# A change to a kernel

A Trainium2 kernel in Tile. Each change is traced through the code before it is run; then its result is given, and at the end why.

## The inputs

From the reference program:

~~~python
D_MODEL = 1024
BATCH = 1
SEQ = 512
DEPTH = 1
GRID_W = 64
CTX_LEN = 256
RET_HEADS = 4
RET_QK = 128
RET_V = 256
RET_CHUNK = 128
RET_ROPE_BASE = 10000.0
MLA_HEADS = 8
MLA_NOPE = 64
MLA_ROPE = 32
MLA_V = 64
MLA_Q_RANK = 384
MLA_KV_RANK = 256
ROPE_BASE = 10000.0
Q_BLOCK = 128
D_FF = -(-8 * D_MODEL // (3 * 256)) * 256
IN_SPLITS = (RET_HEADS * RET_QK, RET_HEADS * RET_QK, RET_HEADS * RET_V, RET_HEADS * RET_V,
             MLA_Q_RANK, MLA_KV_RANK, MLA_ROPE, D_MODEL, D_MODEL)
IN_WIDTH = sum(IN_SPLITS)
LN_EPS = 1e-5
RMS_EPS = 1e-6
kernel_name = 'hybrid_retention_mla_prefix_dit_block'
_drawn_inputs = setup_inputs
def setup_inputs(seed: int = 0) -> dict:
    key = jax.random.key(seed)
    ks = jax.random.split(key, 22)
    f32 = jnp.float32
    beta = (8.0 * DEPTH) ** -0.25
    def nrm(k, shape, scale):
        return jax.random.normal(k, shape, f32) * scale
    dec0 = jnp.log(jnp.exp2(5.0 + jnp.arange(RET_HEADS, dtype=f32)) - 1.0)
    return {
        'x': nrm(ks[0], (BATCH, SEQ, D_MODEL), 1.0),
        'c': nrm(ks[1], (BATCH, D_MODEL), 1.0),
        'ctx': nrm(ks[2], (BATCH, CTX_LEN, D_MODEL), 1.0),
        'c_ctx': nrm(ks[3], (D_MODEL,), 1.0),
        'w_ada': nrm(ks[4], (DEPTH, D_MODEL, 6 * D_MODEL), D_MODEL ** -0.5),
        'b_ada': nrm(ks[5], (DEPTH, 6 * D_MODEL), 0.02),
        'w_in': nrm(ks[6], (DEPTH, D_MODEL, IN_WIDTH), D_MODEL ** -0.5),
        'ret_decay_f': dec0 + nrm(ks[7], (DEPTH, RET_HEADS), 0.1),
        'ret_decay_b': dec0 + nrm(ks[8], (DEPTH, RET_HEADS), 0.1),
        'w_ret_o': nrm(ks[9], (DEPTH, RET_HEADS * RET_V, D_MODEL), beta * (RET_HEADS * RET_V) ** -0.5),
        'mla_q_norm': 1.0 + nrm(ks[10], (DEPTH, MLA_Q_RANK), 0.02),
        'w_uq': nrm(ks[11], (DEPTH, MLA_Q_RANK, MLA_HEADS * (MLA_NOPE + MLA_ROPE)), MLA_Q_RANK ** -0.5),
        'mla_kv_norm': 1.0 + nrm(ks[12], (DEPTH, MLA_KV_RANK), 0.02),
        'w_ukv': nrm(ks[13], (DEPTH, MLA_KV_RANK, MLA_HEADS * (MLA_NOPE + MLA_V)), MLA_KV_RANK ** -0.5),
        'w_mla_o': nrm(ks[14], (DEPTH, MLA_HEADS * MLA_V, D_MODEL), beta * (MLA_HEADS * MLA_V) ** -0.5),
        'w_out': nrm(ks[15], (DEPTH, D_MODEL, D_MODEL), beta * D_MODEL ** -0.5),
        'ln1_g': 1.0 + nrm(ks[16], (DEPTH, D_MODEL), 0.02),
        'ln1_b': nrm(ks[17], (DEPTH, D_MODEL), 0.02),
        'w_gu': nrm(ks[18], (DEPTH, D_MODEL, 2 * D_FF), D_MODEL ** -0.5),
        'w_down': nrm(ks[19], (DEPTH, D_FF, D_MODEL), beta * D_FF ** -0.5),
        'ln2_g': 1.0 + nrm(ks[20], (DEPTH, D_MODEL), 0.02),
        'ln2_b': nrm(ks[21], (DEPTH, D_MODEL), 0.02),
    }
def setup_inputs(seed=0):
    import zlib
    import numpy as np
    out = dict(_drawn_inputs(seed))
    spreads = {}
    factors = {'ctx': 3.847,
     'b_ada': 3.48,
     'mla_q_norm': 8.0,
     'w_uq': 4.912,
     'mla_kv_norm': 8.0,
     'ln1_g': 2.773,
     'ln1_b': 2.757,
     'ln2_g': 2.942,
     'ln2_b': 2.748}
    for name, (base, spread) in spreads.items():
        noise = np.random.default_rng([zlib.crc32(name.encode()), seed]).standard_normal(out[name].shape)
        drawn = base * np.exp(spread * noise) if base else spread * noise
        out[name] = __import__('jax').numpy.asarray(drawn.astype(out[name].dtype))
    for name, factor in factors.items():
        out[name] = (out[name] * factor).astype(out[name].dtype)
    return out
~~~

## The kernel

This version passes the check below. Parts that the changes do not touch are left out, as marked.

~~~python
import math
from contextlib import ExitStack
import numpy as np
import concourse.bass as bass
import concourse.tile as tile
from concourse import mybir
from concourse.masks import make_identity
from concourse._compat import with_exitstack
F32 = mybir.dt.float32
F32R = mybir.dt.float32r
BF16 = mybir.dt.bfloat16
AF = mybir.ActivationFunctionType
ALU = mybir.AluOpType
AX = mybir.AxisListType
PSUM = bass.MemoryType.PSUM
DRAM = bass.MemoryType.DRAM
P = 128
D = 1024
KT = D // P
NL = 512
NC = 256
NA = NL + NC
NTL = NL // P
NTA = NA // P
HR = 4
HM = 8
QR = 384
KVR = 256
DFF = 2816
FT = DFF // P
ALPHA = 2.0 ** 0.25
LN_EPS = 1e-5
RMS_EPS = 1e-6
KS = 128 ** -0.5
SSC = 96 ** -0.5
NPG = 37
NEARLY = 2
NLATE = 4
EG = "acg"
LNK = 1
MV = ((0, 4, 4, 4), (0, 0, 0, 0))
MODK = 1
MR = (2, 2, 2, 2, 1, 1, 0, 0)
KN = 4
RM = (0, 0, 1, 2, 3)
NFW = 1
MG = (0, 0, 0, 0, 1, 1, 2, 2)
QF = 1
KF = 2
LOOK = 2
VH = HM * 65
@with_exitstack
def block(ctx: ExitStack, tc: tile.TileContext, xc, xtok, crow, wada, bada, w_rg, w_rv, w_rqk, w_kv, w_dq,
          w_gr, w_gm, w_ro, dec, ncol, w_qk, w_v, w_mo, w_out, lnrow, w_gu, w_dn, rtab, ktab, qtab, out):
    nc = tc.nc
    V, S, G, T = nc.vector, nc.scalar, nc.gpsimd, nc.tensor
    const = ctx.enter_context(tc.tile_pool(name="const", bufs=1))
    wraw = ctx.enter_context(tc.tile_pool(name="wraw", bufs=3))
    whl = ctx.enter_context(tc.tile_pool(name="whl", bufs=3))
    pgp = ctx.enter_context(tc.tile_pool(name="pg", bufs=NPG))
    hpp = ctx.enter_context(tc.tile_pool(name="hp", bufs=6))
    smp = ctx.enter_context(tc.tile_pool(name="sm", bufs=8))
    drp = ctx.enter_context(tc.tile_pool(name="dr", bufs=1, space=DRAM))
    psb = ctx.enter_context(tc.tile_pool(name="psb", bufs=2, space=PSUM))
    pss = ctx.enter_context(tc.tile_pool(name="pss", bufs=4, space=PSUM))
    uid = [0]
    def nm(s):
        uid[0] += 1
        return f"{s}{uid[0]}"
    def page(shape, dt=F32, n="pg"):
        return pgp.tile(shape, dt, tag="pg", name=nm(n))
    def half(shape, dt=F32, n="hp"):
        return hpp.tile(shape, dt, tag="hp", name=nm(n))
    def small(w, n="sm"):
        return smp.tile([P, w], F32, tag=f"s{w}", name=nm(n))
    def bank(n="ps"):
        return pss.tile([P, 512], F32, tag="ps", name=nm(n))
    def big(n="pb"):
        return psb.tile([P, 2, 512], F32, tag="pb", name=nm(n))
    def split(h, l, src):
        S.copy(h, src)
        V.tensor_tensor(l, src, h.bitcast(F32), ALU.subtract)
    def load(ap, n):
        t = wraw.tile([P, 1024], F32, tag="wr", name=nm("wr"))
        nc.sync.dma_start(t[:, :n], ap)
        return t
    def weight(ap, n=1024):
        r = load(ap, n)
        w = whl.tile([P, 2, 1024], F32R, tag="w", name=nm("w"))
        split(w[:, 0, :n], w[:, 1, :n], r[:, :n])
        return w
    def mm3(o, st, mv, start, stop):
        T.matmul(o, st[0], mv[0], start=start, stop=False)
        T.matmul(o, st[0], mv[1], start=False, stop=False)
        T.matmul(o, st[1], mv[0], start=False, stop=stop)
    scB = [page([P, 1024], n="scB")]
    nc.sync.dma_start(scB[0], crow[0].partition_broadcast(P))
    warm = const.tile([P, 1], F32, name="warm")
    G.memset(warm, 0.0)
    S.activation(warm, warm, AF.Silu)
    S.activation(scB[0], scB[0], AF.Silu)
    bcol = const.tile([P, 48], F32, name="bcol")
    nc.scalar.dma_start(bcol, bada)
    ident = const.tile([P, P], F32, name="ident")
    make_identity(nc, ident)
    ada = const.tile([P, 48], F32, name="ada")
    adac = const.tile([P, 16], F32, name="adac")
    ncols = const.tile([P, 21], F32, name="ncols")
    qn = ncols[:, 0:3]
    kvn = ncols[:, 3:5]
    mhalf = const.tile([P, 8], F32, name="mhalf")
    G.memset(mhalf, -0.5)
    lg = const.tile([P, 8], F32, name="lg")
    nlg = const.tile([P, 8], F32, name="nlg")
    junk = const.tile([P, 1024], BF16, name="junk")
    junka = const.tile([P, QR], BF16, name="junka")
    def dot(b, raw, vec, acc):
        V.scalar_tensor_tensor(junk, raw, 1.0, vec, ALU.mult, ALU.mult, accum_out=acc[:, b:b + 1])
    hL = []
    hC = []
    ablk = []
    sg = [page([P, 2, 512], n="sg") for _ in range(4)]
    rgp = [bank("rg") for _ in range(4)]
    for _ in range(2):
        b2 = big("rgb")
        rgp += [b2[:, 0, :], b2[:, 1, :]]
    for ft in range(KT):
        bs = page([P, 1024], n="ada_s")
        bh = page([P, 1024], n="ada_h")
        nc.sync.dma_start(bs, wada[8 + ft])
        nc.sync.dma_start(bh, wada[ft])
        ablk.append((bs, bh))
        dot(8 + ft, bs, scB[0], ada)
        dot(ft, bh, scB[0], ada)
        V.tensor_scalar(ada[:, 8 + ft:9 + ft], ada[:, 8 + ft:9 + ft], bcol[:, 8 + ft:9 + ft], 1.0, ALU.add, ALU.add)
        V.tensor_scalar(ada[:, ft:ft + 1], ada[:, ft:ft + 1], bcol[:, ft:ft + 1], None, ALU.add)
        xr = load(xc[ft][:, :NL], NL)
        h = page([P, 2, NL], F32R, "hL")
        hL.append(h)
        S.activation(h[:, 0], xr[:, :NL], AF.Identity, bias=ada[:, ft:ft + 1], scale=ada[:, 8 + ft:9 + ft])
        hf = half([P, NL], n="hf")
        V.tensor_scalar(hf, xr[:, :NL], ada[:, 8 + ft:9 + ft], ada[:, ft:ft + 1], ALU.mult, ALU.add)
        V.tensor_tensor(h[:, 1], hf, h[:, 0].bitcast(F32), ALU.subtract)
        w = weight(w_rg[ft])
        for n in range(8):
            c = slice(n * P, (n + 1) * P)
            mm3(rgp[n], (w[:, 0, c], w[:, 1, c]), (h[:, 0], h[:, 1]), ft == 0, ft == KT - 1)
    for n in range(8):
        S.activation(sg[n // 2][:, n % 2], rgp[n], AF.Silu)
    def silu_row(i):
        t = page([P, 1024], n="sc")
        nc.scalar.dma_start(t, crow[i].partition_broadcast(P))
        S.activation(t, t, AF.Silu)
        return t
    scBc = silu_row(1)
    nc.scalar.dma_start(ncols, ncol)
    def context():
        for ft in range(KT):
            bs, bh = ablk[ft]
            dot(8 + ft, bs, scBc, adac)
            dot(ft, bh, scBc, adac)
            V.tensor_scalar(adac[:, 8 + ft:9 + ft], adac[:, 8 + ft:9 + ft], bcol[:, 8 + ft:9 + ft], 1.0, ALU.add, ALU.add)
            V.tensor_scalar(adac[:, ft:ft + 1], adac[:, ft:ft + 1], bcol[:, ft:ft + 1], None, ALU.add)
            xh = half([P, 2, NC], n="xc")
            xr, hf = xh[:, 0], xh[:, 1]
            nc.scalar.dma_start(xr, xc[ft][:, NL:])
            if ft % 2 == 0:
                hC.append(page([P, 2, 2, NC], F32R, "hC"))
            h = hC[-1][:, ft % 2]
            S.activation(h[:, 0], xr, AF.Identity, bias=adac[:, ft:ft + 1], scale=adac[:, 8 + ft:9 + ft])
            V.tensor_scalar(hf, xr, adac[:, 8 + ft:9 + ft], adac[:, ft:ft + 1], ALU.mult, ALU.add)
            V.tensor_tensor(h[:, 1], hf, h[:, 0].bitcast(F32), ALU.subtract)
    def lat(k):
        return hL[k][:, 0], hL[k][:, 1]
    def con(k):
        return hC[k // 2][:, k % 2, 0], hC[k // 2][:, k % 2, 1]
    def tok(k, t):
        a = lat(k) if t < NTL else con(k)
        c = slice((t % NTL) * P, (t % NTL + 1) * P)
        return a[0][:, c], a[1][:, c]
    rt = []
    def decay_setup():
        u8 = small(8)
        d8 = half([P, 8], n="d8")
        nc.scalar.dma_start(d8, dec.partition_broadcast(P))
        V.scalar_tensor_tensor(u8, d8, -1.0, d8, ALU.mult, ALU.min)
        S.activation(u8, u8, AF.Exp)
        s8 = small(8)
        V.tensor_scalar(s8, u8, 2.0, None, ALU.add)
        V.reciprocal(s8, s8)
        V.tensor_tensor(s8, s8, u8, ALU.mult)
        q8 = small(8)
        V.tensor_tensor(q8, s8, s8, ALU.mult)
        V.tensor_scalar(lg, q8, 1.0 / 19, 1.0 / 17, ALU.mult, ALU.add)
        for n in (15, 13, 11, 9, 7, 5, 3, 1):
            V.tensor_tensor(lg, lg, q8, ALU.mult)
            V.tensor_scalar(lg, lg, 1.0 / n, None, ALU.add)
        V.tensor_tensor(lg, lg, s8, ALU.mult)
        V.tensor_scalar(d8, d8, 0.0, None, ALU.min)
        V.scalar_tensor_tensor(lg, lg, -2.0, d8, ALU.mult, ALU.add)
        V.tensor_scalar(nlg, lg, -1.0, None, ALU.mult)
        rt.append(page([P, 2, NL], n="rtab"))
        nc.scalar.dma_start(rt[0], rtab)
    def ramp(n, step, base, chan):
        t = page([P, n], n="ramp")
        G.iota(t, [[step, n]], base=base, channel_multiplier=chan, allow_small_or_imprecise_dtypes=True)
        return t
    def decay(h):
        dl = page([P, 896], n="dl")
        d = ramp(896, 1, -384, -1)
        S.activation(dl, d, AF.Exp, scale=lg[:, h:h + 1])
        S.activation(d, d, AF.Exp, scale=nlg[:, 4 + h:5 + h])
        V.tensor_tensor(dl, dl, d, ALU.min)
        V.tensor_tensor(dl[:, 384:512], dl[:, 384:512], ident, ALU.add)
        dc = page([P, 640], n="dc")
        d = ramp(640, 1, 128, -1)
        S.activation(dc, d, AF.Exp, scale=lg[:, h:h + 1])
        d = ramp(640, -1, 640, 1)
        S.activation(d, d, AF.Exp, scale=lg[:, 4 + h:5 + h])
        V.tensor_tensor(dc, dc, d, ALU.add)
        dec_t[h] = dl, dc
    dec_t = [None] * HR
    def feat(w, base=0, step=P, ktn=KT):
        def st(k):
            c = slice(base + k * step, base + k * step + P)
            return w[:, 0, c], w[:, 1, c]
        return st
    def feat_mm(o, st, mv, ktn=KT):
        for k in range(ktn):
            mm3(o, st(k), mv(k), k == 0, k == ktn - 1)
    rv = [None] * HR
    def values(p, first=()):
        for h in (2 * p, 2 * p + 1):
            rv[h] = [page([P, 2, 2, 256], F32R, "rv") for _ in range(3)]
        acc = [bank("rva") for _ in range(4)]
        b2 = big("rvb")
        acc += [b2[:, 0, :], b2[:, 1, :]]
        for c in range(4):
            w = first[c] if c < len(first) else weight(w_rv[p, c])
            modulation(MV[p][c], True)
            for ts in (range(4), range(4, NTA)):
                for k in (2 * c, 2 * c + 1):
                    ws = slice((k % 2) * 512, (k % 2 + 1) * 512)
                    for t in ts:
                        mm3(acc[t], tok(k, t), (w[:, 0, ws], w[:, 1, ws]), k == 0, k == KT - 1)
        for t in range(NTA):
            for j in range(2):
                d = rv[2 * p + j][t // 2][:, t % 2]
                split(d[:, 0], d[:, 1], acc[t][:, j * 256:(j + 1) * 256])
    def rope(ps, dst):
        t1 = half([P, NL], n="ro1")
        t2 = half([P, NL], n="ro2")
        V.tensor_tensor(t1, ps, rt[0][:, 0], ALU.mult)
        V.tensor_tensor(t2[0:64], ps[64:128], rt[0][0:64, 1], ALU.mult)
        V.tensor_tensor(t2[64:128], ps[0:64], rt[0][64:128, 1], ALU.mult)
        V.tensor_tensor(t1, t1, t2, ALU.add)
        split(dst[:, 0], dst[:, 1], t1)
    rq = [None] * HR
    rk = [None] * HR
    rkc = [None] * HR
    def qk(h, other=iter(())):
        w = weight(w_rqk[h])
        ps = bank("rq")
        feat_mm(ps, feat(w), lat)
        next(other, 0)
        rq[h] = page([P, 2, NL], F32R, "rq")
        rope(ps, rq[h])
        next(other, 0)
        w = weight(w_rqk[4 + h])
        ps = bank("rk")
        feat_mm(ps, feat(w), lat)
        next(other, 0)
        rk[h] = page([P, 2, NL], F32R, "rk")
        rope(ps, rk[h])
        next(other, 0)
        pc = bank("rkc")
        feat_mm(pc[:, :NC], feat(w), con)
        if h % 2 == 0:
            rkc[h] = page([P, 2, 2, NC], F32R, "rkc")
            rkc[h + 1] = rkc[h][:, 1]
            rkc[h] = rkc[h][:, 0]
        split(rkc[h][:, 0], rkc[h][:, 1], pc[:, :NC])
        for _ in other:
            pass
    rns = [None] * HR
    def attend(h):
        dl, dc = dec_t[h]
        acc = [big("av"), big("av")]
# ... lines 289 to 309 left out
        mv = smp.tile([P, NTL, 2], F32, tag="mv", name=nm("mv"))
# ... lines 311 to 314 left out
        rs = small(4)
# ... lines 316 to 321 left out
    def gate(h):
        rn = rns[h]
        for v in range(2):
            pt = bank("rt")
            for t in range(NTL):
                T.transpose(pt[:, t * P:(t + 1) * P], rn[:, t, v * P:(v + 1) * P], ident)
            V.tensor_tensor(sg[h][:, v], pt, sg[h][:, v], ALU.mult)
    def rsq(dst, src, scale, eps):
        n = dst.shape[1]
        G.tensor_scalar(dst, src, scale, eps, ALU.mult, ALU.add)
        G.tensor_tensor(dst, dst, mhalf[:, :n], ALU.pow)
    def q_low_rank():
        acc = [bank("dqa") for _ in range(4)]
# ... lines 335 to 348 left out
    def q_features(dn):
        dq = [page([P, 2, NL], F32R, "dq") for _ in range(3)]
        for f in range(3):
            ps = bank("ptd")
            for t in range(NTL):
                T.transpose(ps[:, t * P:(t + 1) * P], dn[t // 2][:, t % 2, f * P:(f + 1) * P], ident)
            S.activation(dq[f][:, 0], ps, AF.Copy, scale=qn[:, f:f + 1])
            V.scalar_tensor_tensor(dq[f][:, 1], ps, qn[:, f:f + 1], dq[f][:, 0].bitcast(F32), ALU.mult, ALU.subtract)
        return dq
# ... lines 358 to 360 left out
        acc = [x for _ in range(2) for b2 in (big("kvb"),) for x in (b2[:, 0], b2[:, 1])]
# ... lines 362 to 396 left out
    def kv_features(ckl, ckc, kr):
# ... lines 398 to 405 left out
        pc = bank("ptc")
# ... lines 407 to 413 left out
        k4 = page([P, 2, NL], F32R, "k4")
        k4c = page([P, 2, NC], F32R, "k4c")
        for d, t0, n in ((k4, 0, NTL), (k4c, NTL, 2)):
            ps = bank("ptr")
            for t in range(n):
                T.transpose(ps[:, t * P:(t + 1) * P], kr[:, t0 + t].rearrange("p a b -> p (a b)"), ident)
            split(d[:, 0], d[:, 1], ps[:, :n * P])
        return ck, cc, k4, k4c
    gr = [None] * 4
    gm = [None] * 4
    def gates(src, dst, n):
        if n % 2 == 0:
            dst[n // 2] = page([P, 2, NL], n="gate")
        w = weight(src[n])
        ps = bank("gt")
        feat_mm(ps, feat(w), lat)
        S.activation(dst[n // 2][:, n % 2], ps, AF.Sigmoid)
    mods = list(range(16, 48))
    def modulation(n, paged=False):
        for _ in range(n):
            if mods:
                b = mods.pop(0)
                if paged:
                    r = page([P, 1024], n="ada_m")
                    nc.sync.dma_start(r, wada[b])
                else:
                    r = load(wada[b], 1024)
                dot(b, r, scB[0], ada)
    def run(g):
        for _ in g:
            pass
    for n in range(6):
        gates(w_gr, gr, n)
    first = [weight(w_rv[0, c]) for c in range(NFW)]
    context()
    decay_setup()
    values(0, first)
    decay(0)
    qk(0)
    decay(1)
    qk(1, attend(0))
    gates(w_gr, gr, 6)
    gate(0)
    run(attend(1))
    decay(2)
    values(1)
    gate(1)
    qk(2)
# ... lines 462 to 464 left out
    gate(2)
    run(attend(3))
    scB[0] = silu_row(0)
    dn = q_low_rank()
    gate(3)
    lr = kv_low_rank()
    for n in range(8):
        gates(w_gm, gm, n)
        modulation(MG[n])
        if n == QF:
            dq = q_features(dn)
# ... lines 476 to 478 left out
    for n in range(8):
        g = page([P, 2, NL], F32R, "gtd")
        split(g[:, 0], g[:, 1], sg[n // 2][:, n % 2])
        gt.append((g[:, 0], g[:, 1]))
    wq = [None]
    qs_ = [None] * HM
    def keys(pr):
        w = wq[0] = weight(w_qk[pr])
        ps, pc = bank("kn"), bank("knc")
        for f in range(2):
            mm3(ps, feat(w, 768)(f), (ck[f][:, 0], ck[f][:, 1]), f == 0, f == 1)
        for f in range(2):
            mm3(pc[:, :NC], feat(w, 768)(f), (cc[:, f, 0], cc[:, f, 1]), f == 0, f == 1)
        for z in range(2):
            i = 2 * (pr % 2) + z
            r = slice(64 * z, 64 * z + 64)
            split(kl[i][r, 0], kl[i][r, 1], ps[r])
            split(kc[i][r, 0], kc[i][r, 1], pc[r, :NC])
    def queries(h):
        e = h % 2
        w = wq[0]
        ps = bank("mq")
        for f in range(3):
            mm3(ps, feat(w, e * QR)(f), (dq[f][:, 0], dq[f][:, 1]), f == 0, f == 2)
        ro = slice(0, 32) if e else slice(64, 96)
        sw = slice(32, 64) if e else slice(96, 128)
        qf = half([P, NL], n="qf")
        V.tensor_tensor(qf, ps, qt[:, e], ALU.mult)
        q2 = half([P, NL], n="q2")
        V.tensor_tensor(q2[ro], ps[sw], qs[ro], ALU.mult)
        V.tensor_tensor(qf[ro], qf[ro], q2[ro], ALU.add)
        q = qs_[h] = page([P, 2, NL], F32R, "mq")
        split(q[:, 0], q[:, 1], qf)
    def row_max(h):
        i = 2 * (h // 2 % 2) + h % 2
        q = qs_[h]
        mx = small(4)
        for t in range(NTL):
            c = slice(t * P, (t + 1) * P)
            ps = big("sc")
            T.matmul(ps[:, 0], q[:, 0, c], kl[i][:, 0], start=True, stop=True)
            T.matmul(ps[:, 1, :NC], q[:, 0, c], kc[i][:, 0], start=True, stop=True)
            V.tensor_reduce(mx[:, t:t + 1], ps.rearrange("p a b -> p (a b)")[:, :NA], AX.X, ALU.max)
            yield
        ps = bank("mr")
        for t in range(NTL):
            T.transpose(ps[0:1, t * P:(t + 1) * P], mx[:, t:t + 1], ident)
        r = 32 if h % 2 else 96
        S.activation(q[r:r + 1, 0], ps[0:1], AF.Copy, scale=-1.0)
    pos = [None]
    def mix(h, ou):
        e = h % 2
        i = 2 * (h // 2 % 2) + e
        q = qs_[h]
        if e == 0:
            pos[0] = big("po")
        po = pos[0][:, e]
        pend = []
        def head(j):
            if j < NTL:
                st = kl[i][:, 0, j * P:(j + 1) * P], kl[i][:, 1, j * P:(j + 1) * P]
            else:
                c = slice((j - NTL) * P, (j - NTL + 1) * P)
                st = kc[i][:, 0, c], kc[i][:, 1, c]
            ps = bank("st")
            mm3(ps, st, (q[:, 0], q[:, 1]), True, True)
            ex = half([P, NL], n="ex")
            S.activation(ex, ps, AF.Exp, scale=SSC)
            pt = page([P, 2, NL], F32R, "pt")
            split(pt[:, 0], pt[:, 1], ex)
            pend.append(pt)
        for j in range(LOOK):
            head(j)
        for j in range(NTA):
            if j + LOOK < NTA:
                head(j + LOOK)
            pt = pend[j]
            vh = vt[j][:, h * 65:(h + 1) * 65]
            T.matmul(po[:65], vh, pt[:, 0], start=j == 0, stop=False)
            T.matmul(po[:64], vt[j][:, VH + h * 64:VH + (h + 1) * 64], pt[:, 0], start=False, stop=False)
            T.matmul(po[:65], vh, pt[:, 1], start=False, stop=j == NTA - 1)
            yield
        S.copy(sums[32 * e:32 * e + 1], po[64:65])
        S.copy(ou[64 * e:64 * e + 64], po[:64])
    def divide(ou):
        ps = bank("s1")
        for t in range(NTL):
            T.transpose(ps[:, t * 64:(t + 1) * 64], sums[:, t * P:(t + 1) * P], ident[:64, :64])
        rc = small(8)
        V.reciprocal(rc.rearrange("p (t e) -> p t e", e=2),
                     ps[:, :256].rearrange("p (t a b) -> p t a b", t=NTL, a=2)[:, :, :, 0])
        ps = bank("s2")
        for t in range(NTL):
            T.transpose(ps[0:2, t * P:(t + 1) * P], rc[:, 2 * t:2 * t + 2], ident)
        rr = page([2, 2, NL], F32R, "rr")
        split(rr[:, 0], rr[:, 1], ps[0:2])
        ps = bank("s3")
        T.matmul(ps, sel, rr[:, 0], start=True, stop=False)
        T.matmul(ps, sel, rr[:, 1], start=False, stop=True)
        V.tensor_tensor(ou, ps, ou, ALU.mult)
        o = page([P, 2, NL], F32R, "om")
        split(o[:, 0], o[:, 1], ou)
        return o
    om = []
    def retention_out(n):
        w = weight(w_ro[n])
        ps = bank("ro")
        feat_mm(ps, feat(w), lambda k: gt[k])
        V.tensor_tensor(gr[n // 2][:, n % 2], ps, gr[n // 2][:, n % 2], ALU.mult)
        modulation(MR[n])
    for n in range(8):
        retention_out(n)
        if n == KN:
            qt = page([P, 2, NL], n="qtab")
            nc.scalar.dma_start(qt, qtab[:, :2])
            qs = page([P, NL], n="qtabs")
            nc.scalar.dma_start(qs, qtab[:, 2])
            kl = [page([P, 2, NL], F32R, "kl") for _ in range(4)]
            kcp = [page([P, 2, 2, NC], F32R, "kc") for _ in range(2)]
            kc = [kcp[i // 2][:, i % 2] for i in range(4)]
            for i in range(4):
                r = slice(64, 128) if i % 2 == 0 else slice(0, 64)
                nc.gpsimd.dma_start(kl[i][r], k4[r])
                nc.gpsimd.dma_start(kc[i][r], k4c[r])
            sums = page([64, NL], n="sums")
            G.memset(sums, 1.0)
            sel = const.tile([2, P], F32R, name="sel")
            S.copy(sel.rearrange("k (a b) -> k a b", a=2), ident[0:2, 0:2].unsqueeze(2).broadcast_to([2, 2, 64]))
            keys(0)
        if n == KN + 1:
            queries(0)
        if n == KN + 2:
            queries(1)
    V.tensor_tensor(ada[:, 16:48], ada[:, 16:48], bcol[:, 16:48], ALU.add)
    w = weight(w_v)
    m = row_max(0)
    vt = []
    for t in range(NTA):
        for _ in range(RM.count(t)):
            next(m, 0)
        v = page([P, VH + 512], F32R, "mv")
        ps = bank("mv")
        for f in range(2):
            if t < NTL:
                st = ck[f][:, 0, t * P:(t + 1) * P], ck[f][:, 1, t * P:(t + 1) * P]
            else:
                c = slice((t - NTL) * P, (t - NTL + 1) * P)
                st = cc[:, f, 0, c], cc[:, f, 1, c]
            ws = slice(f * 512, (f + 1) * 512)
            mm3(ps, st, (w[:, 0, ws], w[:, 1, ws]), f == 0, f == 1)
        vh = v[:, :VH].rearrange("p (h e) -> p h e", e=65)
        p3 = ps.rearrange("p (h e) -> p h e", e=64)
        S.copy(vh[:, :, :64], p3)
        S.activation(vh[:, :, 64:65], p3[:, :, :1], AF.Identity, bias=1.0, scale=0.0)
        V.tensor_tensor(v[:, VH:].rearrange("p (h e) -> p h e", e=64), p3, vh[:, :, :64].bitcast(F32), ALU.subtract)
        vt.append(v)
    def gu_weight(n):
        r = load(w_gu[n], 1024)
        wh = page([P, 1024], F32R, "wgh")
        wl = page([P, 1024], F32R, "wgl")
        split(wh, wl, r)
        return lambda k: (wh[:, k * P:(k + 1) * P], wl[:, k * P:(k + 1) * P])
    wg = []
    def early(ns):
        for n in ns:
            wg.append(gu_weight(n))
            yield
    eg = early(range(2 * NEARLY))
    def ahead(p):
        for _ in range(EG.count(p)):
            next(eg, 0)
    for h in range(HM - 1):
        if h % 2 == 0:
            ou = half([P, NL], n="ou")
        m = mix(h, ou)
        r = row_max(h + 1)
        next(r)
        next(r)
        next(m)
        next(r)
        next(r)
        next(m)
        run(r)
        if h == HM - 2:
            ahead("a")
        next(m)
        if h == HM - 2:
            ahead("b")
        if h % 2 == 0 and h + 2 < HM:
            keys(h // 2 + 1)
        if h + 2 < HM:
            queries(h + 2)
        next(m)
        if h % 2 == 0 and h:
            om.append(divide(opr))
        if h == HM - 2:
            ahead("c")
        next(m)
        if h == HM - 2:
            ahead("d")
        run(m)
        opr = ou
    wm = [None] * 8
    mp = [None] * 8
    def merge_mm(n, ks):
        if n % 2 == 0 and wm[n] is None:
            wm[n] = wm[n + 1] = weight(w_mo[n // 2])
        if mp[n] is None:
            mp[n] = bank("mo")
        st = feat(wm[n], (n % 2) * 512)
        for k in ks:
            mm3(mp[n], st(k), (om[k][:, 0], om[k][:, 1]), k == 0, k == 3)
    m = mix(HM - 1, ou)
    next(m)
    ahead("e")
    next(m)
    merge_mm(0, range(3))
    next(m)
    ahead("f")
    next(m)
    merge_mm(1, range(3))
    run(m)
    ahead("g")
    om.append(divide(ou))
    mg = [page([P, 2, NL], F32R, "mg") for _ in range(8)]
    for n in range(8):
        merge_mm(n, range(3, 4) if n < 2 else range(4))
        m = half([P, NL], n="mt")
        V.tensor_tensor(m, mp[n], gm[n // 2][:, n % 2], ALU.mult)
        V.tensor_tensor(m, m, gr[n // 2][:, n % 2], ALU.add)
        split(mg[n][:, 0], mg[n][:, 1], m)
        ahead(str(n))
    grow = drp.tile([2, 8, P], F32, name="grow")
    nc.scalar.dma_start(grow[0].rearrange("k p -> p k"), ada[:, 16:24])
    nc.scalar.dma_start(grow[1].rearrange("k p -> p k"), ada[:, 40:48])
    def rowb(ap):
        t = page([P, 1024], n="row")
        nc.scalar.dma_start(t, ap.partition_broadcast(P))
        return t
    sc2 = const.tile([P, 8], F32, name="sc2")
    sh2 = const.tile([P, 8], F32, name="sh2")
    V.tensor_scalar(sh2, ada[:, 32:40], 1.0, None, ALU.add)
    V.tensor_tensor(sc2, sh2, ncols[:, 5:13], ALU.mult)
    V.tensor_tensor(sh2, sh2, ncols[:, 13:21], ALU.mult)
    V.tensor_tensor(sh2, sh2, ada[:, 24:32], ALU.add)
    def moments(z):
        st = smp.tile([P, 2, 6], F32, tag="st", name=nm("st"))
        mv = small(2)
        for i in range(2):
            V.bn_stats(st[:, i], z[:, i * 512:(i + 1) * 512])
        V.bn_aggr(mv, st)
        rs = small(1)
        rsq(rs, mv[:, 1:2], 1.0, LN_EPS)
        return mv[:, 0:1], rs
    def residual(z, ps, gate, r):
        for i in range(2):
            c = slice(i * 512, (i + 1) * 512)
            V.tensor_tensor(z[:, c], ps[i], gate[:, c], ALU.mult)
        V.scalar_tensor_tensor(z, r, ALPHA, z, ALU.mult, ALU.add)
    g1B = rowb(grow[0].rearrange("k p -> (k p)"))
    h2 = [page([P, 2, NL], F32R, "h2") for _ in range(8)]
    def one_mm(acc, wd, src, k, kn, tp, i):
        c = slice((2 * tp + i) * P, (2 * tp + i + 1) * P)
        for n in range(2):
            ws = slice(n * 512, (n + 1) * 512)
            mm3(acc[i][n], (src[k][:, 0, c], src[k][:, 1, c]), (wd[0][:, ws], wd[1][:, ws]), k == 0, k == kn - 1)
    def pair_mm(acc, wd, src, k, kn, tp):
        for i in range(2):
            one_mm(acc, wd, src, k, kn, tp, i)
    def accumulators(tp, n):
        if tp == 0:
            a, b = big(n), big(n)
            return [[a[:, 0], a[:, 1]], [b[:, 0], b[:, 1]]]
        a = [bank(n) for _ in range(4)]
        return [a[:2], a[2:]]
# ... lines 754 to 771 left out
    def first_norm(tp, acc, zs):
        for i in range(2):
            xr = load(xtok[2 * tp + i], 1024)
            z = page([P, 1024], n="z")
            residual(z, acc[i], g1B, xr)
            yield
            mean, rs = moments(z)
            if tp == 0:
                V.scalar_tensor_tensor(mean, mean, -1.0, rs, ALU.mult, ALU.mult)
                S.activation(z, z, AF.Identity, bias=mean, scale=rs)
            else:
                V.tensor_scalar(z, z, mean, rs, ALU.subtract, ALU.mult)
            zs.append(z)
            yield
        yield from to_features(tp, zs)
    def output_projection(tp, acc, other):
        ws = []
        for k in range(KT):
            w = weight(w_out[k])
            if tp == 0 or k < KT - 3:
                pair_mm(acc, (w[:, 0], w[:, 1]), mg, k, KT, tp)
            else:
                ws.append((k, w))
            if k >= LNK:
                next(other, 0)
        run(other)
        for i in range(2):
            for k, w in ws:
                one_mm(acc, (w[:, 0], w[:, 1]), mg, k, KT, tp, i)
    zs = [[], []]
    acc = accumulators(0, "wo")
    output_projection(0, acc, eg)
    acc1 = accumulators(1, "wo")
    output_projection(1, acc1, first_norm(0, acc, zs[0]))
    def activate(pab, t, c, n):
        sa = half([P, n], n="sa")
        S.activation(sa, pab[0], AF.Silu)
        V.tensor_tensor(sa, pab[1], sa, ALU.mult)
        split(t[:, 0, c], t[:, 1, c], sa)
    tt = [page([P, 2, NL], F32R, "tt") for _ in range(NEARLY)]
    ln = first_norm(1, acc1, zs[1])
    for _ in range(4):
        next(ln)
    for tp in range(2):
        c = slice(tp * 256, tp * 256 + 256)
        if tp == 1:
            run(ln)
        for f in range(NEARLY):
            pab = []
            for s in range(2):
                ps = bank("gu")
                feat_mm(ps[:, :256], wg[2 * f + s], lambda k: (h2[k][:, 0, c], h2[k][:, 1, c]))
                pab.append(ps[:, :256])
            activate(pab, tt[f], c, 256)
    x1 = zs[0] + zs[1]
    for f in range(NEARLY, FT):
        pab = []
        for s in range(2):
            w = weight(w_gu[2 * f + s])
            ps = bank("gu")
            feat_mm(ps, feat(w), lambda k: (h2[k][:, 0], h2[k][:, 1]))
            pab.append(ps)
        t = page([P, 2, NL], F32R, "tt")
        activate(pab, t, slice(0, NL), NL)
        tt.append(t)
        if f == 4:
            l1g = rowb(lnrow[0])
            l1b = rowb(lnrow[1])
        if 4 <= f < 8:
            V.tensor_tensor(x1[f - 4], x1[f - 4], l1g, ALU.mult)
            V.tensor_tensor(x1[f - 4], x1[f - 4], l1b, ALU.add)
    g2B = rowb(grow[1].rearrange("k p -> (k p)"))
    l2g = rowb(lnrow[2])
    l2b = rowb(lnrow[3])
    def final_norm(t, acc):
        z = page([P, 1024], n="z2")
        residual(z, acc, g2B, x1[t])
        yield
        mean, rs = moments(z)
        V.scalar_tensor_tensor(z, z, mean, l2g, ALU.subtract, ALU.mult)
        yield
        for n in range(2):
            c = slice(n * 512, (n + 1) * 512)
            V.scalar_tensor_tensor(z[:, c], z[:, c], rs, l2b[:, c], ALU.mult, ALU.add)
            nc.sync.dma_start(out[t * P:(t + 1) * P, c], z[:, c])
        yield
    acc = accumulators(0, "wd")
    for k in range(FT):
        w = weight(w_dn[k])
        pair_mm(acc, (w[:, 0], w[:, 1]), tt, k, FT, 0)
    acc1 = accumulators(1, "wd")
    ln = iter([x for i in range(2) for x in (final_norm(i, acc[i]),)])
    cur = next(ln)
    for k in range(FT - NLATE):
        w = weight(w_dn[k])
        pair_mm(acc1, (w[:, 0], w[:, 1]), tt, k, FT, 1)
        if k and cur is not None and next(cur, 1) == 1:
            cur = next(ln, None)
            if cur is not None:
                next(cur)
    def last_norm(t, acc):
        z = page([P, 1024], n="z2")
        st = smp.tile([P, 2, 6], F32, tag="st", name=nm("st"))
        hs = [slice(n * 512, (n + 1) * 512) for n in range(2)]
        for n, c in enumerate(hs):
            V.tensor_tensor(z[:, c], acc[n], g2B[:, c], ALU.mult)
            V.scalar_tensor_tensor(z[:, c], x1[t][:, c], ALPHA, z[:, c], ALU.mult, ALU.add)
            V.bn_stats(st[:, n], z[:, c])
        mv = small(2)
        V.bn_aggr(mv, st)
        rs = small(1)
        rsq(rs, mv[:, 1:2], 1.0, LN_EPS)
        for c in hs:
            V.scalar_tensor_tensor(z[:, c], z[:, c], mv[:, 0:1], l2g[:, c], ALU.subtract, ALU.mult)
        for n, c in enumerate(hs):
            V.scalar_tensor_tensor(z[:, c], z[:, c], rs, l2b[:, c], ALU.mult, ALU.add)
            (nc.sync if n else nc.scalar).dma_start(out[t * P:(t + 1) * P, c], z[:, c])
    wl = []
    for k in range(FT - NLATE, FT):
        r = load(w_dn[k], 1024)
        a = page([P, 1024], F32R, "wdh")
        b = page([P, 1024], F32R, "wdl")
        split(a, b, r)
        wl.append((k, a, b))
    for i in range(2):
        c = slice((2 + i) * P, (3 + i) * P)
        for n in range(2):
            ws = slice(n * 512, (n + 1) * 512)
            for k, a, b in wl:
                mm3(acc1[i][n], (tt[k][:, 0, c], tt[k][:, 1, c]), (a[:, ws], b[:, ws]), False, k == FT - 1)
        last_norm(2 + i, acc1[i])
_NAMES = ["xc", "xtok", "crow", "wada", "bada", "w_rg", "w_rv", "w_rqk", "w_kv", "w_dq", "w_gr", "w_gm", "w_ro", "dec",
          "ncol", "w_qk", "w_v", "w_mo", "w_out", "lnrow", "w_gu", "w_dn", "rtab", "ktab", "qtab"]
def _tables():
    f = np.float32
    half = np.arange(64, dtype=f)
    fr = np.power(f(10000.0), -half / f(64)).astype(f)
    ang = np.arange(NL, dtype=f)[None, :] * fr[:, None]
    c, s = np.cos(ang).astype(f), np.sin(ang).astype(f)
    rtab = np.stack([np.concatenate([c, c]), np.concatenate([-s, s])], 1)
    f8 = np.power(f(10000.0), -np.arange(8, dtype=f) / f(8)).astype(f)
    t = np.arange(NL)
    parts = []
    for pos in ((t // 64).astype(f), (t % 64).astype(f)):
        a = pos[:, None] * f8[None, :]
        co, si = np.cos(a).astype(f), np.sin(a).astype(f)
        parts.append((np.concatenate([co, co], 1), np.concatenate([-si, si], 1)))
    cs = np.concatenate([parts[0][0], parts[1][0]], 1)
    sn = np.concatenate([parts[0][1], parts[1][1]], 1)
    ktab = np.stack([cs, sn], 1).reshape(NTL, P, 2, 32).transpose(1, 0, 2, 3)
    one = np.ones((64, NL), f)
    zero = np.zeros((32, NL), f)
    qtab = np.stack([np.concatenate([one, cs.T, zero]), np.concatenate([cs.T, zero, one]),
                     np.concatenate([sn.T, zero, sn.T, zero])], 1)
    return rtab, ktab, qtab
def _layout(x, c, ctx, c_ctx, w_ada, b_ada, w_in, ret_decay_f, ret_decay_b, w_ret_o, mla_q_norm, w_uq, mla_kv_norm,
            w_ukv, w_mla_o, w_out, ln1_g, ln1_b, w_gu, w_down, ln2_g, ln2_b):
    def feat(w):
        k, n = w.shape
        return w.reshape(k // P, P, n // P, P).transpose(2, 1, 0, 3).reshape(n // P, P, k)
    def token(w, step):
        k, n = w.shape
        return w.reshape(k // (P * step), step, P, n).transpose(0, 2, 1, 3).reshape(k // (P * step), P, step * n)
    def col(v):
        return v.reshape(-1, P).T
# ... lines 937 to 953 left out
    rtab, ktab, qtab = _tables()
# ... lines 955 to 982 left out
def kernel(**inputs):
# ... lines 984 to 988 left out
    for name in _NAMES:
        a = np.ascontiguousarray(lay[name])
        arrays[f"in_{name}_dram"] = a
        args.append(nc.dram_tensor(f"in_{name}_dram", a.shape, mybir.dt.from_np(a.dtype), kind="ExternalInput").ap())
    o = nc.dram_tensor("out_0_dram", (NL, D), F32, kind="ExternalOutput").ap()
# ... lines 994 to 998 left out
~~~

## The check

Each version is built for the chip and then run in the instruction-level simulator with its race detector on. The run must end, and the outputs must be finite and agree with the reference within bounds. A version can fail by a data race, a semaphore race, a deadlock, NaN or inf, wrong values, a read of memory that it has not written, or a refusal by the build. The simulator fills memory that was never written with NaN and refuses most reads of bytes that still belong to an earlier tile. Tile gives a tile its slot at its first write; tiles of one tag take their slots in the order in which the code first writes them, while other ready work may be reordered; a deadlock over slots is found when the kernel is built.

## Change 1, to the kernel above

~~~diff
--- before.py
+++ after.py
@@ -33,21 +33,22 @@
 RMS_EPS = 1e-6
 KS = 128 ** -0.5
 SSC = 96 ** -0.5
-NPG = 37
+NPG = 29
 NEARLY = 2
-NLATE = 4
+NLATE = 7
 EG = "acg"
+LAST = "mmmmmmgd01"
 LNK = 1
 MV = ((0, 4, 4, 4), (0, 0, 0, 0))
 MODK = 1
 MR = (2, 2, 2, 2, 1, 1, 0, 0)
 KN = 4
 RM = (0, 0, 1, 2, 3)
-NFW = 1
 MG = (0, 0, 0, 0, 1, 1, 2, 2)
 QF = 1
 KF = 2
-LOOK = 2
+LOOK = 4
+PAT = ("rrrrmarmkqdmmmc", "rrrmmramkqrmdmc")
 VH = HM * 65
 @with_exitstack
 def block(ctx: ExitStack, tc: tile.TileContext, xc, xtok, crow, wada, bada, w_rg, w_rv, w_rqk, w_kv, w_dq,
@@ -58,6 +59,7 @@
     wraw = ctx.enter_context(tc.tile_pool(name="wraw", bufs=3))
     whl = ctx.enter_context(tc.tile_pool(name="whl", bufs=3))
     pgp = ctx.enter_context(tc.tile_pool(name="pg", bufs=NPG))
+    e8p = ctx.enter_context(tc.tile_pool(name="e8", bufs=8))
     hpp = ctx.enter_context(tc.tile_pool(name="hp", bufs=6))
     smp = ctx.enter_context(tc.tile_pool(name="sm", bufs=8))
     drp = ctx.enter_context(tc.tile_pool(name="dr", bufs=1, space=DRAM))
@@ -69,6 +71,8 @@
         return f"{s}{uid[0]}"
     def page(shape, dt=F32, n="pg"):
         return pgp.tile(shape, dt, tag="pg", name=nm(n))
+    def eight(shape, dt=F32, n="e8"):
+        return e8p.tile(shape, dt, tag="e8", name=nm(n))
     def half(shape, dt=F32, n="hp"):
         return hpp.tile(shape, dt, tag="hp", name=nm(n))
     def small(w, n="sm"):
@@ -119,32 +123,43 @@
     hL = []
     hC = []
     ablk = []
-    sg = [page([P, 2, 512], n="sg") for _ in range(4)]
     rgp = [bank("rg") for _ in range(4)]
     for _ in range(2):
         b2 = big("rgb")
         rgp += [b2[:, 0, :], b2[:, 1, :]]
+    first = []
+    def first_loads(ft):
+        bs, bh, r = page([P, 1024], n="ada_s"), page([P, 1024], n="ada_h"), page([P, 1024], n="wr")
+        xp = page([P, 2, NL], n="xr") if ft % 2 == 0 else first[-1][3]
+        loads = [(bs, wada[8 + ft]), (bh, wada[ft]), (xp[:, ft % 2], xc[ft][:, :NL])]
+        loads.insert(1 if ft else 3, (r, w_rg[ft]))
+        for d, src in loads:
+            nc.sync.dma_start(d, src)
+        ablk.append((bs, bh))
+        first.append((bs, bh, r, xp))
+    first_loads(0)
+    first_loads(1)
     for ft in range(KT):
-        bs = page([P, 1024], n="ada_s")
-        bh = page([P, 1024], n="ada_h")
-        nc.sync.dma_start(bs, wada[8 + ft])
-        nc.sync.dma_start(bh, wada[ft])
-        ablk.append((bs, bh))
+        if ft + 2 < KT:
+            first_loads(ft + 2)
+        bs, bh, r, xp = first[ft]
+        xr = xp[:, ft % 2]
         dot(8 + ft, bs, scB[0], ada)
         dot(ft, bh, scB[0], ada)
         V.tensor_scalar(ada[:, 8 + ft:9 + ft], ada[:, 8 + ft:9 + ft], bcol[:, 8 + ft:9 + ft], 1.0, ALU.add, ALU.add)
         V.tensor_scalar(ada[:, ft:ft + 1], ada[:, ft:ft + 1], bcol[:, ft:ft + 1], None, ALU.add)
-        xr = load(xc[ft][:, :NL], NL)
-        h = page([P, 2, NL], F32R, "hL")
+        h = eight([P, 2, NL], F32R, "hL")
         hL.append(h)
-        S.activation(h[:, 0], xr[:, :NL], AF.Identity, bias=ada[:, ft:ft + 1], scale=ada[:, 8 + ft:9 + ft])
+        S.activation(h[:, 0], xr, AF.Identity, bias=ada[:, ft:ft + 1], scale=ada[:, 8 + ft:9 + ft])
         hf = half([P, NL], n="hf")
-        V.tensor_scalar(hf, xr[:, :NL], ada[:, 8 + ft:9 + ft], ada[:, ft:ft + 1], ALU.mult, ALU.add)
+        V.tensor_scalar(hf, xr, ada[:, 8 + ft:9 + ft], ada[:, ft:ft + 1], ALU.mult, ALU.add)
         V.tensor_tensor(h[:, 1], hf, h[:, 0].bitcast(F32), ALU.subtract)
-        w = weight(w_rg[ft])
+        w = whl.tile([P, 2, 1024], F32R, tag="w", name=nm("w"))
+        split(w[:, 0], w[:, 1], r)
         for n in range(8):
             c = slice(n * P, (n + 1) * P)
             mm3(rgp[n], (w[:, 0, c], w[:, 1, c]), (h[:, 0], h[:, 1]), ft == 0, ft == KT - 1)
+    sg = [page([P, 2, 512], n="sg") for _ in range(4)]
     for n in range(8):
         S.activation(sg[n // 2][:, n % 2], rgp[n], AF.Silu)
     def silu_row(i):
@@ -444,10 +459,10 @@
             pass
     for n in range(6):
         gates(w_gr, gr, n)
-    first = [weight(w_rv[0, c]) for c in range(NFW)]
+    wv = [weight(w_rv[0, 0])]
     context()
     decay_setup()
-    values(0, first)
+    values(0, wv)
     decay(0)
     qk(0)
     decay(1)
@@ -589,12 +604,12 @@
     for n in range(8):
         retention_out(n)
         if n == KN:
-            qt = page([P, 2, NL], n="qtab")
+            qt = eight([P, 2, NL], n="qtab")
             nc.scalar.dma_start(qt, qtab[:, :2])
-            qs = page([P, NL], n="qtabs")
+            qs = eight([P, NL], n="qtabs")
             nc.scalar.dma_start(qs, qtab[:, 2])
-            kl = [page([P, 2, NL], F32R, "kl") for _ in range(4)]
-            kcp = [page([P, 2, 2, NC], F32R, "kc") for _ in range(2)]
+            kl = [eight([P, 2, NL], F32R, "kl") for _ in range(4)]
+            kcp = [eight([P, 2, 2, NC], F32R, "kc") for _ in range(2)]
             kc = [kcp[i // 2][:, i % 2] for i in range(4)]
             for i in range(4):
                 r = slice(64, 128) if i % 2 == 0 else slice(0, 64)
@@ -652,30 +667,20 @@
             ou = half([P, NL], n="ou")
         m = mix(h, ou)
         r = row_max(h + 1)
-        next(r)
-        next(r)
-        next(m)
-        next(r)
-        next(r)
-        next(m)
+        for o in PAT[h % 2]:
+            if o == "r":
+                next(r, 0)
+            if o == "m":
+                next(m, 0)
+            if o == "k" and h % 2 == 0 and h + 2 < HM:
+                keys(h // 2 + 1)
+            if o == "q" and h + 2 < HM:
+                queries(h + 2)
+            if o == "d" and h % 2 == 0 and h:
+                om.append(divide(opr))
+            if o in "ac" and h == HM - 2:
+                ahead(o)
         run(r)
-        if h == HM - 2:
-            ahead("a")
-        next(m)
-        if h == HM - 2:
-            ahead("b")
-        if h % 2 == 0 and h + 2 < HM:
-            keys(h // 2 + 1)
-        if h + 2 < HM:
-            queries(h + 2)
-        next(m)
-        if h % 2 == 0 and h:
-            om.append(divide(opr))
-        if h == HM - 2:
-            ahead("c")
-        next(m)
-        if h == HM - 2:
-            ahead("d")
         run(m)
         opr = ou
     wm = [None] * 8
@@ -689,18 +694,16 @@
         for k in ks:
             mm3(mp[n], st(k), (om[k][:, 0], om[k][:, 1]), k == 0, k == 3)
     m = mix(HM - 1, ou)
-    next(m)
-    ahead("e")
-    next(m)
-    merge_mm(0, range(3))
-    next(m)
-    ahead("f")
-    next(m)
-    merge_mm(1, range(3))
-    run(m)
-    ahead("g")
-    om.append(divide(ou))
-    mg = [page([P, 2, NL], F32R, "mg") for _ in range(8)]
+    for o in LAST:
+        if o == "m":
+            next(m, 0)
+        if o in "01":
+            merge_mm(int(o), range(3))
+        if o == "d":
+            om.append(divide(ou))
+        if o in "efg":
+            ahead(o)
+    mg = [eight([P, 2, NL], F32R, "mg") for _ in range(8)]
     for n in range(8):
         merge_mm(n, range(3, 4) if n < 2 else range(4))
         m = half([P, NL], n="mt")
@@ -808,7 +811,7 @@
         S.activation(sa, pab[0], AF.Silu)
         V.tensor_tensor(sa, pab[1], sa, ALU.mult)
         split(t[:, 0, c], t[:, 1, c], sa)
-    tt = [page([P, 2, NL], F32R, "tt") for _ in range(NEARLY)]
+    tt = [eight([P, 2, NL], F32R, "tt") for _ in range(NEARLY)]
     ln = first_norm(1, acc1, zs[1])
     for _ in range(4):
         next(ln)
@@ -831,15 +834,15 @@
             ps = bank("gu")
             feat_mm(ps, feat(w), lambda k: (h2[k][:, 0], h2[k][:, 1]))
             pab.append(ps)
-        t = page([P, 2, NL], F32R, "tt")
+        t = (eight if f < 8 else page)([P, 2, NL], F32R, "tt")
         activate(pab, t, slice(0, NL), NL)
         tt.append(t)
-        if f == 4:
+        if f == 9:
             l1g = rowb(lnrow[0])
             l1b = rowb(lnrow[1])
-        if 4 <= f < 8:
-            V.tensor_tensor(x1[f - 4], x1[f - 4], l1g, ALU.mult)
-            V.tensor_tensor(x1[f - 4], x1[f - 4], l1b, ALU.add)
+        if 9 <= f < 13:
+            V.tensor_tensor(x1[f - 9], x1[f - 9], l1g, ALU.mult)
+            V.tensor_tensor(x1[f - 9], x1[f - 9], l1b, ALU.add)
     g2B = rowb(grow[1].rearrange("k p -> (k p)"))
     l2g = rowb(lnrow[2])
     l2b = rowb(lnrow[3])
@@ -859,32 +862,43 @@
     for k in range(FT):
         w = weight(w_dn[k])
         pair_mm(acc, (w[:, 0], w[:, 1]), tt, k, FT, 0)
-    acc1 = accumulators(1, "wd")
+    acc1 = [bank("wd") for _ in range(4)]
+    acc1.append(big("wd")[:, 0, :256])
+    pc = [[(slice(n * 512, (n + 1) * 512), acc1[n]) for n in range(2)],
+          [(slice(0, 512), acc1[2]), (slice(512, 768), acc1[3][:, :256]), (slice(768, 1024), acc1[4])]]
+    def second_mm(i, p, k, w):
+        c = slice((2 + i) * P, (3 + i) * P)
+        ws, a = p
+        mm3(a, (tt[k][:, 0, c], tt[k][:, 1, c]), (w[0][:, ws], w[1][:, ws]), k == 0, k == FT - 1)
     ln = iter([x for i in range(2) for x in (final_norm(i, acc[i]),)])
     cur = next(ln)
     for k in range(FT - NLATE):
         w = weight(w_dn[k])
-        pair_mm(acc1, (w[:, 0], w[:, 1]), tt, k, FT, 1)
+        for i in range(2):
+            for p in pc[i]:
+                second_mm(i, p, k, (w[:, 0], w[:, 1]))
         if k and cur is not None and next(cur, 1) == 1:
             cur = next(ln, None)
             if cur is not None:
                 next(cur)
-    def last_norm(t, acc):
+    def last_norm(t, pieces):
         z = page([P, 1024], n="z2")
-        st = smp.tile([P, 2, 6], F32, tag="st", name=nm("st"))
-        hs = [slice(n * 512, (n + 1) * 512) for n in range(2)]
-        for n, c in enumerate(hs):
-            V.tensor_tensor(z[:, c], acc[n], g2B[:, c], ALU.mult)
+        st = smp.tile([P, 4, 6], F32, tag="st4", name=nm("st"))
+        for c, a in pieces:
+            V.tensor_tensor(z[:, c], a, g2B[:, c], ALU.mult)
             V.scalar_tensor_tensor(z[:, c], x1[t][:, c], ALPHA, z[:, c], ALU.mult, ALU.add)
-            V.bn_stats(st[:, n], z[:, c])
+            for q in range(c.start // 256, c.stop // 256):
+                V.bn_stats(st[:, q], z[:, q * 256:(q + 1) * 256])
         mv = small(2)
         V.bn_aggr(mv, st)
         rs = small(1)
         rsq(rs, mv[:, 1:2], 1.0, LN_EPS)
-        for c in hs:
+        for n in range(2):
+            c = slice(n * 512, (n + 1) * 512)
             V.scalar_tensor_tensor(z[:, c], z[:, c], mv[:, 0:1], l2g[:, c], ALU.subtract, ALU.mult)
-        for n, c in enumerate(hs):
-            V.scalar_tensor_tensor(z[:, c], z[:, c], rs, l2b[:, c], ALU.mult, ALU.add)
+        for n in range(2):
+            c = slice(n * 512, (n + 1) * 512)
+            (V if n else G).scalar_tensor_tensor(z[:, c], z[:, c], rs, l2b[:, c], ALU.mult, ALU.add)
             (nc.sync if n else nc.scalar).dma_start(out[t * P:(t + 1) * P, c], z[:, c])
     wl = []
     for k in range(FT - NLATE, FT):
@@ -893,13 +907,14 @@
         b = page([P, 1024], F32R, "wdl")
         split(a, b, r)
         wl.append((k, a, b))
-    for i in range(2):
-        c = slice((2 + i) * P, (3 + i) * P)
-        for n in range(2):
-            ws = slice(n * 512, (n + 1) * 512)
-            for k, a, b in wl:
-                mm3(acc1[i][n], (tt[k][:, 0, c], tt[k][:, 1, c]), (a[:, ws], b[:, ws]), False, k == FT - 1)
-        last_norm(2 + i, acc1[i])
+    for k, a, b in wl:
+        for p in pc[0]:
+            second_mm(0, p, k, (a, b))
+    last_norm(2, pc[0])
+    for p in pc[1]:
+        for k, a, b in wl:
+            second_mm(1, p, k, (a, b))
+    last_norm(3, pc[1])
 _NAMES = ["xc", "xtok", "crow", "wada", "bada", "w_rg", "w_rv", "w_rqk", "w_kv", "w_dq", "w_gr", "w_gm", "w_ro", "dec",
           "ncol", "w_qk", "w_v", "w_mo", "w_out", "lnrow", "w_gu", "w_dn", "rtab", "ktab", "qtab"]
 def _tables():
~~~

### Trace

Step 1. The hunks, in order.
- Constants: NPG 37 to 29, NLATE 4 to 7, LOOK 2 to 4; new `LAST` and `PAT`; NFW removed.
- New pool e8, 8 slots, and helper `eight`.
- First loop: loads go through `first_loads` two steps ahead, `r` and `xp` become pages, `hL` moves to e8, `sg` is made after the loop.
- `first` becomes `wv` for `values(0, wv)`.
- qt, qs, kl, kcp move to e8.
- The head loop for h = 0..6 is driven by `PAT`; the tail for head 7 by `LAST`.
- mg and tt[0..7] move to e8; the ln1 scaling moves to f = 9..12.
- Down projection: the second half's accumulators are four banks plus a 256-column piece of a big. `last_norm` works over pieces, with tag st4 and one GpSimd instruction.

Step 2. Space. The largest page is `[P, VH + 512]` = 1032 × 4 = 4128 B. Before: 37 × 4128 = 152736. After: 29 × 4128 + 8 × 4096 = 152480. Tag st4 adds 8 × 96 = 768 B, so growth is 512 B. The printed pools: wraw 12288, whl 24576, hp 12288, pages 152480, junk and junka 2816, other consts about 1.8 KB, small tags about 2.6 KB, near 208.8 KB in bytes against about 212,800. About 4 KB stays free on the printed tags; some of `attend` is unseen, but only 512 B are new.

Step 3. First loop. At ft = 0, loads 0 and 1 are already issued and load 2 is added; at ft = 5, load 7 is added; at ft = 6 and 7 none. Do pages run out? At ft = 5: scB 1, ablk 16, r for 5, 6, 7, and two xp pages, 22 of 29. After the loop: 17 + sg 4. With scBc and three gr pages that is 25, and `context` frees two ablk pages per step as it adds hC. `xp[:, ft % 2]` is DMA-written by `first_loads(ft)` before its reads. `first[-1][3]` for odd ft is the preceding even entry's page. Nothing is wrong here.

Step 4. e8 generations. 8 hL; then qt, qs, four kl, two kcp = 8; then 8 mg; then tt 0..7 = 8. hL is last read by `gates(w_gm, ...)`, before n == KN. kl and kc are last read in head 7, before mg is written. mg is last read in `output_projection(1, ...)`, before tt[0]. Each generation waits only on earlier code.

Step 5. Pages in the head loop. Base: gr 4, gm 4, vt 6, sums 1, ck and cc 3 (as their indexing suggests; kv_features is partly unseen), dq 3 = 21. Head 0: qs_ two, pt five (LOOK 4 plus one) = 28. At h = 2, the `d` comes with qs_ 3, 4 and four pt: 21 + 2 + 4 + rr 1 = 28; rr is finished before om is written. At h = 3: 21 + om 1 + 2 + 5 = 29. At h = 4, first m: 29 again, then keys(3) frees ck and cc. It fits exactly.

Step 6. `PAT`. String 0 `"rrrrmarmkqdmmmc"` holds five r and five m; string 1 `"rrrmmramkqrmdmc"` also. `row_max` has four yields and a final part, so the fifth r completes it, and `run(r)` follows anyway. `mix` has a yield per j, six, and then code after the loop; five m's are followed by `run(m)`, which executes the remainder. k precedes q, so wq is set. This hunk is consistent.

Step 7. `LAST = "mmmmmmgd01"` and head 7. Is the generator driven to its end? The characters are six m, then g, d, 0, 1. `mix` reads `for j in range(NTA):` with NTA = 768 / 128 = 6 and `yield` at the end of each trip. The first next runs four heads, then j = 0 and stops; the third stops after j = 2; the sixth stops after j = 5, at that trip's yield. A seventh next would be needed for
`S.copy(sums[32 * e:32 * e + 1], po[64:65])` and `S.copy(ou[64 * e:64 * e + 64], po[:64])`.
The diff deletes the old `run(m)` of this tail. No `run(m)` follows the `LAST` loop, and `m` is next rebound by `m = half([P, NL], n="mt")`. So for e = 1 neither copy is ever emitted.

Step 8. Consequence. `ou` is allocated at h = 6, and `mix(6)` writes only `ou[0:64]`. Rows 64..127 belong to head 7 and have no other writer before `d`. `divide(ou)` executes `V.tensor_tensor(ou, ps, ou, ALU.mult)` over all 128 partitions, so it reads 64 partitions that this tile never wrote. The hp slots have cycled many times through ex, qf and q2, so those bytes belong to an earlier tile, or are NaN if never written. `sums[32:33]` still holds head 5's sums, which are written and finite, so the transposes and reciprocal before it give no earlier error. The refused read comes at the multiply.

Step 9. Could some order rescue it? The copies are absent from the instruction stream, so no schedule supplies them.

Step 10. Remaining places. In the tail, acc1[4] takes a psb slot only when acc[0] is released by `final_norm(0)`, which is traced from k = 1, after acc1[4]'s first matmul. That residual runs on VectorE and needs only finished accumulators, x1, g2B and a page; it does not wait on the blocked matmul, so no cycle. The pieces cover 0..1024 with separate banks, as the Trainium skill's PSUM page requires of groups open at once on the same quadrants that each clear a whole bank. bn_stats indexes 0..3 are each written once. Late pages: x1 2, rows 3, tt 7, wl 14, z 1 = 27. The 15 loop trips finish both `final_norm` generators by k = 6. The GpSimd `scalar_tensor_tensor` has SBUF operands only; the Trainium skill does not say whether that op is offered there, which leaves a small chance of a refusal.

Step 11. Weighing. The certain fault is step 7: head 7's results are never copied out, and `divide` reads the unwritten half of `ou`. Wrong values from stale `sums` would follow, but the read is met first. The forecast is a failure by a read of memory not written by this tile.

Verdict before the run: it reads memory that it has not written, or goes out of bounds (chance of passing: 3 in 100).

### Result

The version was refused by the build.

~~~text
ValueError: I-7679: Engine Pool is invalid for TensorScalarPtr instruction. Must be DVE. A scalar_tensor_tensor runs only on the Vector engine (DVE), and the compiler refuses the program. Use nc.vector.scalar_tensor_tensor
  line 1010, in kernel: block(tc, *args, o)
  line 913, in block: last_norm(2, pc[0])
  line 901, in last_norm: (V if n else G).scalar_tensor_tensor(z[:, c], z[:, c], rs, l2b[:, c], ALU.mult, ALU.add)
~~~

## Trying a fix

The refusal comes from `last_norm(2, pc[0])`: `scalar_tensor_tensor` lowers to TensorScalarPtr, which runs on DVE only. The change's `(V if n else G)` sends the n = 0 half to Pool. Step 10 left this as a small chance. The repair issues both halves on `V`; the pieces and the two output queues stay. No other printed line calls this op on `G`. The build stopped before any run, so the fault of step 7 remains behind it: `LAST` advances `mix(HM - 1, ou)` six times, to its sixth `yield`, and the copies into `sums` and `ou[64:128]` come only on a seventh. One more `m` before `d` supplies them where the deleted `run(m)` did, and keeps the string as the driver.

~~~diff
--- before.py
+++ after.py
@@ -38,5 +38,5 @@
 NLATE = 7
 EG = "acg"
-LAST = "mmmmmmgd01"
+LAST = "mmmmmmmgd01"
 LNK = 1
 MV = ((0, 4, 4, 4), (0, 0, 0, 0))
@@ -899,5 +899,5 @@
         for n in range(2):
             c = slice(n * 512, (n + 1) * 512)
-            (V if n else G).scalar_tensor_tensor(z[:, c], z[:, c], rs, l2b[:, c], ALU.mult, ALU.add)
+            V.scalar_tensor_tensor(z[:, c], z[:, c], rs, l2b[:, c], ALU.mult, ALU.add)
             (nc.sync if n else nc.scalar).dma_start(out[t * P:(t + 1) * P, c], z[:, c])
     wl = []
~~~

Both halves now use an engine that accepts the op, and the seventh `m` ends head 7's generator, so both copies precede `divide(ou)`. No tile is added. Slot planning was not reached in the refused build: pages come to exactly 29 at heads 3 and 4, and `acc1[4]` waits for a released big. Recounting finds no cycle. About 4 KB of SBUF stays free on the printed tags; left-out lines are the main remaining risk. Chance of passing: 85 in 100.

The patched version passed the check.

The run confirms that the build accepts both halves on `V`, that the unchanged e8, page and PSUM plan builds, and that the outputs agree. The patch cures the refusal and gives up only the GpSimd share of `last_norm`. The engine repair was not run with the shorter `LAST`, so the unwritten read of step 8 is argued from the code, not proven by a run; the patched version was not run on a chip.

## Why change 1 failed

An operation is tied to the engines that implement it, and `scalar_tensor_tensor` is one for the Vector engine only; the rule is the builder's, and operand memory plays no part. Before the change `last_norm` issued both halves on `V`. The second rule, by recount: a generator advanced once per yield stops at its last yield, and what follows takes one more resumption. The deleted `run(m)` gave it.

On a chip. The build refuses this version, so no program exists and nothing reaches a chip.

The trace in hindsight. Step 10 reached the deciding line and closed it too cheaply, as "a small chance of a refusal". Operand memory was checked, but the engine's support for the operation was not settled. In the printed code every earlier `scalar_tensor_tensor` goes through `V`, while `G` issues `memset`, `iota`, `tensor_scalar` and `tensor_tensor`. This was a first use on a new engine, and it deserved first place.

Step 11 ranked wrongly: its forecast was "a failure by a read of memory not written by this tile". Its words "the read is met first" compare that read only with wrong values from stale `sums`. A build refusal precedes any simulated read.

Steps 7 to 9 stand on recount, but that fault was not run by itself: the refused version was never simulated, and the patched version mends it together with the engine.

To carry over. When a change moves an instruction to another engine through an expression such as `(V if n else G)`, check that the builder accepts that operation on each engine it can select, apart from operand memory. Settle that question first: where the build refuses, no fault that only a run can meet is reached.
